# A change to a kernel

A Trainium2 kernel in raw Bass. Each change is traced through the code before it is run; then its result is given, and at the end why.

## The inputs

From the reference program:

~~~python
D_MODEL = 2048
BATCH = 1
SEQ = 256
DEPTH = 2
N_META = 16
N_A = DEPTH // 2
N_B = DEPTH - N_A
HG_KDIM = 128
HG_HEADS = D_MODEL // HG_KDIM
HG_FDIM = HG_HEADS * HG_KDIM
HG_VDIM = D_MODEL // HG_HEADS
CHUNK = 64
FOX_HEADS = 16
FOX_HDIM = D_MODEL // FOX_HEADS
Q_BLOCK = 128
EPS = 1e-6
MASK_VALUE = -1e30
DEPTH_2 = 1
D_MIX = D_MODEL
CONV_CH = D_MIX // 2
HEAD_DIM = 64
N_Q_HEADS = (D_MIX - CONV_CH) // HEAD_DIM
N_KV_HEADS = 2
GQA_GROUP = N_Q_HEADS // N_KV_HEADS
ATTN_CH = N_Q_HEADS * HEAD_DIM
KV_CH = N_KV_HEADS * HEAD_DIM
IN_COLS = 2 * CONV_CH + ATTN_CH + 2 * KV_CH
CONV_K = 31
WINDOW = 128
BLOCK = 128
ROT_DIM = HEAD_DIM // 4
ROPE_THETA = 500000.0
N_KEYS = 128
N_EXPERTS = N_KEYS * N_KEYS
PEER_HEADS = 8
PEER_KEY_DIM = 256
PEER_HALF = PEER_KEY_DIM // 2
PEER_TOPK = 16
PEER_CHUNK = 128
_drawn_inputs = setup_inputs
def setup_inputs(seed=0):
    out = dict(first_inputs(seed))
    for name, value in second_inputs(seed + 1).items():
        if name != "x":
            out[name + "_2"] = value
    return out
def setup_inputs(seed=0):
    import zlib
    import numpy as np
    out = dict(_drawn_inputs(seed))
    spreads = {}
    factors = {'gamma_lb': 3.989,
     'a_out_norm': 2.921,
     'kv_norm': 5.494,
     'fox_b_f': 3.08,
     'fox_k_norm': 7.097,
     'b_norm': 5.394,
     'b_q_norm': 7.122,
     'norm1_g_2': 9.299,
     'conv_ln_g_2': 28.96,
     'conv_ln_b_2': 30.04,
     'q_norm_g_2': 31.841,
     'k_norm_g_2': 32.836,
     'attn_sinks_2': 57.656,
     'norm2_g_2': 21.488,
     'b_in_2': 8.0,
     'conv_dw_b_2': 8.0}
    for name, (base, spread) in spreads.items():
        noise = np.random.default_rng([zlib.crc32(name.encode()), seed]).standard_normal(out[name].shape)
        drawn = base * np.exp(spread * noise) if base else spread * noise
        out[name] = __import__('jax').numpy.asarray(drawn.astype(out[name].dtype))
    for name, factor in factors.items():
        out[name] = (out[name] * factor).astype(out[name].dtype)
    return out
~~~

## The kernel

This version passes the check below. Parts that the changes do not touch are left out, as marked.

~~~python
from contextlib import ExitStack
import numpy as np
import concourse.bass as bass
from concourse import mybir
ALU = mybir.AluOpType
ACT = mybir.ActivationFunctionType
F32 = mybir.dt.float32
F32R = mybir.dt.float32r
BF16 = mybir.dt.bfloat16
U32 = mybir.dt.uint32
I32 = mybir.dt.int32
AX_X = mybir.AxisListType.X
P = 128
D = 2048
KT = D // P
META = 16
SEQ = 256
L = META + SEQ
# ... lines 19 to 28 left out
TOPK = 16
# ... lines 30 to 43 left out
TILES = T_PEERQ + 2 * PEER_HEADS
SUBKEYS = 128
SEGS = 2
SEG = SUBKEYS // SEGS
T_U = [TILES + 2 * SEG * n for n in range(SEGS)]
T_V = [t + SEG for t in T_U]
TILES_ALL = TILES + 2 * SUBKEYS
STEP = 8
PARAMS = {}
# ... lines 53 to 60 left out
CONSTS = {}
# ... lines 62 to 72 left out
def constants():
    c = np.zeros((P, N_CONSTS), np.float32)
    def put(name, a):
        at, n = CONSTS[name]
# ... lines 77 to 83 left out
    for base in (0, HD):
# ... lines 85 to 117 left out
def static(v):
    return isinstance(v, int)
def need(eng, sem, value):
    if not static(value) or value > 0:
        eng.wait_ge(sem, value)
def within(i, n):
    return not static(i) or 0 <= i < n
class Chain:
    def __init__(self, eng, sem):
        self.eng, self.sem, self.base, self.n = eng, sem, 0, 0
    def link(self, ins):
        ins.then_inc(self.sem, 1)
        self.n += 1
        self.eng.wait_ge(self.sem, self.base + self.n)
    def run(self, body, full, count, tail):
        for i in range(full + 1):
            before = self.n
            body(i)
        per = self.n - before
        total = self.base + self.n
        with self.eng.Fori(full + 1, count) as i:
            self.base, self.n = total + (i - (full + 1)) * per, 0
            body(i)
            assert self.n == per
        self.base, self.n = total + (count - full - 1) * per, 0
        for i in range(count, count + tail):
            body(i)
class Named:
    pass
class Tile:
    def __init__(self, base, i, s):
        self.q = (base + s) % 4
        self.m = i + (base + s) // 4
        self.n = 4 * self.m + self.q
    def next(self):
        t = Tile.__new__(Tile)
        t.q = (self.q + 1) % 4
        t.m = self.m + (self.q == 3)
        t.n = self.n + 1
        return t
def build(nc, hT_in, params_in, consts_in, masks_in, pos_in, keys_in, w_in, u_in, v_in, out):
    with ExitStack() as ctx:
        def sem(name):
            return ctx.enter_context(nc.semaphore(name))
        def tensor(stack, name, shape, dt=F32, **kw):
            return stack.enter_context(nc.sbuf_tensor(name, shape, dt, **kw))
        params = tensor(ctx, "params", [P, N_PARAMS])
        consts = tensor(ctx, "consts", [P, N_CONSTS])
        rinv = tensor(ctx, "rinv", [P, L])
# ... lines 167 to 171 left out
        whi = tensor(ctx, "whi", [P, 4, D // 2], F32R)
        wlo = tensor(ctx, "wlo", [P, 4, D // 2], F32R)
        hT = tensor(ctx, "hT", [P, KT, L])
        xb = (tensor(ctx, "xb_hi", [P, KT, L], F32R), tensor(ctx, "xb_lo", [P, KT, L], F32R))
        innermost = ExitStack()
        xa = (tensor(innermost, "xa_hi", [P, KT, L], F32R), tensor(innermost, "xa_lo", [P, KT, L], F32R))
        bank = [ctx.enter_context(nc.psum_tensor(f"bank{i}", [P, 512], F32)) for i in range(8)]
# ... lines 179 to 182 left out
                tensor(st, "g_" + name, [P, L]) for name in ("qr", "fr", "vr", "zr", "qs", "fg", "kk", "zs", "sq_q",
                                                             "sq_f", "sq_z", "logf", "cum", "dmid", "dlast", "e_mid",
                                                             "e_nmid", "e_cum", "e_last", "qi", "ki", "qe", "ks",
                                                             "osq", "lnv", "rn", "on", "mm"))
# ... lines 187 to 219 left out
        with ExitStack() as st:
# ... lines 221 to 231 left out
            with ExitStack() as s2:
                c.side = tensor(s2, "c_side", [P, 8, SEQ])
# ... lines 234 to 241 left out
            c.stat = tensor(st, "c_stat", [P, 2, 16])
            c.posi = tensor(st, "c_posi", [P, SEQ], I32)
        innermost.close()
        e = Named()
# ... lines 246 to 268 stand in the diff
            r.keys = tensor(st, "r_keys", [P, 2 * PEER_HEADS, P])
            r.qT = tensor(st, "r_qT", [P, SEQ])
            r.work = tensor(st, "r_work", [P, GROUPS, SEQ])
            r.top = tensor(st, "r_top", [P, GROUPS, 2, TOPK])
# ... lines 273 to 283 left out
        def par(name, j=0, n=1, rows=P):
            at = PARAMS[name][0]
            return params[0:rows, bass.ds(at + j, n)]
        def con(name, rows=P):
            at, n = CONSTS[name]
            return consts[0:rows, at:at + n]
        token_at = {nc.scalar: 0, nc.vector: 0, nc.gpsimd: 0}
        def lone(eng):
            token_at[eng] = (token_at[eng] + 1) % 8
            k = 8 * list(token_at).index(eng) + token_at[eng]
            if eng is nc.scalar:
                eng.activation(token[:, k:k + 1], con("one"), ACT.Copy)
            elif eng is nc.vector:
                eng.memset(token[:, k:k + 1], 0.0)
            else:
                eng.tensor_tensor(token[:, k:k + 1], con("one"), con("one"), ALU.add)
        def at3(t, j, cols=slice(None)):
            return t[:, bass.ds(j, 1), cols]
        def one3(ap):
            return ap.rearrange("p (a n) -> p a n", a=1)
# ... lines 304 to 306 left out
        w_lo_done = [sem("w_lo_done0"), sem("w_lo_done1")]
        halves_done = sem("halves_done")
        evacuated = sem("evacuated")
# ... lines 310 to 323 left out
        def split_hi(act, t):
            act.wait_ge(w_loaded[t.q], 16 * t.m + 16)
            for half in range(2):
                need(act, halves_done, 2 * t.n + half - 3)
                act.activation(whi[:, (2 * t.q + half) % 4, :], raw[:, t.q, half * 1024:(half + 1) * 1024],
                               ACT.Copy).then_inc(w_hi_done, 1)
        def split_lo(eng, t, half):
            eng.wait_ge(w_hi_done, 2 * t.n + half + 1)
            slot = (2 * t.q + half) % 4
            eng.tensor_tensor(wlo[:, slot, :], raw[:, t.q, half * 1024:(half + 1) * 1024],
                              whi[:, slot, :].bitcast(F32), ALU.subtract).then_inc(w_lo_done[half], 1)
        def project(te, t, x, cols, skipped=0):
            n = cols.stop - cols.start
            need(te, evacuated, t.n - 1 - skipped)
            ps = bank[t.q % 2][:, 0:n]
            for half in range(2):
                te.wait_ge(w_lo_done[half], t.n + 1)
                if static(t.n) and t.n in FIRST:
                    te.wait_ge(x_split, SPLITS[t.n] - (8 if half == 0 else 0))
                slot = (2 * t.q + half) % 4
                for k in range(8):
                    kk = half * 8 + k
                    hi, lo = whi[:, slot, k * P:(k + 1) * P], wlo[:, slot, k * P:(k + 1) * P]
# ... lines 347 to 349 left out
                last.then_inc(halves_done, 1)
        def landed(eng, t):
            eng.wait_ge(halves_done, 2 * t.n + 2)
# ... lines 353 to 363 left out
        def out_tensor(te, ch, spec):
            base, x, cols, _, _, _ = spec
            n = cols.stop - cols.start
            if base not in FIRST:
                te.wait_ge(x_split, SPLITS[base])
            def body(i):
                for s in range(4):
                    project(te, Tile(base, i, s), x, slice(0, n))
            ch.run(body, 0, KT // 4, 0)
            te.wait_ge(sq_added, ADDED_BEFORE[base] + KT)
            te.wait_ge(root_done, {T_AOUT: 1, T_BOUT: 2, T_WOUT: 3}[base])
            te.matmul(SUM[:, 0:n], con("ones"), root[:, 0:n], start=True, stop=True).then_inc(sum_done, 1)
        def out_scalar(act, ch, spec):
            base, _, cols, gain, y, _ = spec
            n = cols.stop - cols.start
            def body(i):
                for s in range(4):
# ... lines 381 to 383 left out
                    if within(j - 1, KT):
                        act.wait_ge(evacuated, t.n)
# ... lines 386 to 395 left out
            act.wait_ge(sum_done, SUM_BEFORE[base] + 1)
# ... lines 397 to 400 left out
        def out_vector(ve, ch, spec, halves):
            base, _, cols, gain, y, nroot = spec
            n = cols.stop - cols.start
            def body(i):
                for s in range(4):
                    j, t = out_steps(base, i, s)
                    if within(j - 1, KT):
                        ve.wait_ge(halves_done, 2 * t.n)
                        ve.tensor_tensor(at3(hT, j - 1, cols), one3(bank[(t.q + 3) % 4 % 2][:, 0:n]),
                                         at3(hT, j - 1, cols), ALU.add).then_inc(evacuated, 1)
# ... lines 411 to 413 left out
                    if within(j - 1, KT):
                        ve.wait_ge(x_hi_done, SPLITS[base] + j)
                        ve.scalar_tensor_tensor(at3(y[1], j - 1, slice(0, n)), at3(hT, j - 1, cols),
                                                par(gain, j - 1), at3(y[0], j - 1, slice(0, n)).bitcast(F32),
                                                ALU.mult, ALU.subtract).then_inc(x_split, 1)
                        ve.wait_ge(sq_done, SQ_BEFORE[base] + j)
                        if static(j) and j == 1:
                            ins = ve.tensor_copy(root[:, 0:n], sq2[:, 0, 0:n])
                        else:
                            ve.wait_ge(sq_added, ADDED_BEFORE[base] + j - 1)
# ... lines 424 to 427 left out
            ve.wait_ge(w_lo_done[0], base + 1)
            ch.run(body, 1, 4, 1)
            ve.wait_ge(root_done, ROOT_AFTER[base])
            ve.reciprocal(rinv[:, 0:n], root[:, 0:n]).then_inc(rinv_done, 1)
        ROOT_AFTER = {T_AOUT: 2, T_BOUT: 3, T_WOUT: 4}
        def out_pool(po, ch, spec, halves):
            base = spec[0]
            def body(i):
                for s in range(4):
                    for half in halves:
                        split_lo(po, Tile(base, i, s).next(), half)
# ... lines 439 to 462 left out
        B_VT, B_KT, B_AT, B_DS, B_O = bank[3], bank[4], bank[5], bank[6], bank[7]
# ... lines 464 to 471 left out
        def hgrn_tensor(te, ch):
# ... lines 473 to 480 left out
            def body(h):
# ... lines 482 to 485 left out
                if within(h - 2, HEADS):
                    te.wait_ge(osq_done, h - 1)
                    te.matmul(SUM[:, 0:L], con("ones"), g.osq[:], start=True, stop=True).then_inc(osum_done, 1)
                if within(p, HEADS):
                    te.wait_ge(evacuated, 4 * p + 3)
# ... lines 491 to 493 left out
                    te.transpose(B_VT[0:META, 2 * P:3 * P], g.vr[:, 0:META], con("ident")).then_inc(vT_done, 1)
# ... lines 495 to 509 left out
                if within(p, HEADS):
# ... lines 511 to 516 left out
                    for chs in ((0, 1, 3), (2, 4)):
                        for c_ in chs:
                            cs, rows, n = span(c_)
                            if c_ < NCH:
                                ds = te.matmul(B_DS[:, c_ * P:(c_ + 1) * P], g.kst[rows, n, :], g.v[rows, n, :],
# ... lines 522 to 693 left out
            def body(h):
                for s in range(4):
                    split_lo(po, Tile(T_HGRN, h, s).next(), 1)
# ... lines 697 to 704 left out
            def body(i):
                for u in range(2):
                    h = 2 * i + u
                    if within(h, HEADS):
                        project(te, Tile(T_KV, i, 2 * u), xa, cols_all)
                        project(te, Tile(T_KV, i, 2 * u + 1), xa, cols_all)
                        te.wait_ge(ksq_done, h + 1)
                        need(te, krn_done, h)
                        if static(h) and h == 0:
                            te.wait_ge(root_done, 2)
                        te.matmul(SUM[:, 0:L], con("ones"), f.ksq[:], start=True, stop=True).then_inc(ksum_done, 1)
# ... lines 716 to 791 left out
            def body(i):
                for s in range(4):
                    split_lo(po, Tile(T_KV, i, s).next(), 1)
# ... lines 795 to 943 left out
            def body(i):
                for u in range(2):
                    h = 2 * i + u
                    if within(h, HEADS):
                        split_lo(po, Tile(T_QZ, i, 2 * u).next(), 1)
                    if within(h - 1, HEADS):
                        need(po, scores_done, h - 1)
                        po.tensor_tensor(f.LA[:], f.LF[:], con_onehot(h - 1).broadcast_to([P, SEQ]), ALU.mult).then_inc(aug_done, 1)
                        need(po, pt_done, h - 1)
                        po.tensor_copy(one3(f.vs[:]), at3(f.vT, h - 1)).then_inc(vs_done, 1)
                    if within(h, HEADS):
                        split_lo(po, Tile(T_QZ, i, 2 * u + 1).next(), 1)
                    if static(h) and h == HEADS:
                        break
# ... lines 958 to 970 left out
            def body(i):
                for s in range(4):
                    project(te, Tile(T_CONV, i, s), xb, slice(0, SEQ))
            ch.run(body, 0, CONV_T // 2, 0)
        def conv_scalar(act, ch):
            def body(i):
                for u in range(2):
                    j = 2 * i + u
                    if within(j, CONV_T):
                        split_hi(act, Tile(T_CONV, i, 2 * u).next())
                    if within(j - 1, CONV_T):
                        act.wait_ge(evacuated, Tile(T_CONV, i, 2 * u).n)
                        need(act, hconv_done, j - 1)
                        act.activation(c.sg[:], c.gr[:], ACT.Sigmoid, bias=par("b_in", CONV_T + j - 1))\
                            .then_inc(csig_done, 1)
                    if within(j, CONV_T):
                        split_hi(act, Tile(T_CONV, i, 2 * u + 1).next())
                    if within(j - 1, CONV_T):
                        side_products(act, j)
# ... lines 990 to 1058 left out
            def body(i):
                for s in range(4):
                    for half in range(2):
                        split_lo(po, Tile(T_CONV, i, s).next(), half)
                    if s % 2 and within(2 * i + s // 2 - 1, CONV_T):
                        side_sum(po, 2 * i + s // 2)
# ... lines 1065 to 1148 left out
        def swa_scalar(act, ch):
            for s in range(NSLOT + 6):
# ... lines 1151 to 1171 left out
                if s == 3:
                    act.wait_ge(S.mean, 1)
                    act.activation(c.mu[:], B_TB[:, 0:SEQ], ACT.Copy, scale=1.0 / (CONV_T * P)).then_inc(S.mu, 1)
# ... lines 1175 to 1187 left out
                if s - 2 in CONV_SLOTS:
                    k = CONV_SLOTS.index(s - 2)
                    act.wait_ge(S.cm, k + 1)
                    act.activation(xa[0][:, k, 0:SEQ], c.cm[:], ACT.Copy).then_inc(x_hi_done, 1)
# ... lines 1192 to 1205 left out
                if 0 <= j < NQ:
                    act.wait_ge(evacuated, T_SWQ + j + 1)
# ... lines 1208 to 1223 left out
                if s in CONV_SLOTS:
# ... lines 1225 to 1227 left out
                    act.activation(c.ar[:], c.kr[:], ACT.Ln, bias=con("one")).then_inc(S.cy, 1)
                j = s - 8
                if 0 <= j < NQ:
                    act.wait_ge(S.m, j + 1)
                    act.activation(xa[0][:, CONV_T + j, 0:SEQ], c.mm[:], ACT.Copy).then_inc(x_hi_done, 1)
        CONV_SLOTS = [6 + k for k in range(CONV_T)]
        def swa_vector(ve, ch):
            xcount = [0]
            def lo_part(tile_k, src):
                xcount[0] += 1
                ve.wait_ge(x_hi_done, SPLITS[T_CONV] + xcount[0])
                ve.tensor_tensor(xa[1][:, tile_k, 0:SEQ], src, xa[0][:, tile_k, 0:SEQ].bitcast(F32),
                                 ALU.subtract).then_inc(x_split, 1)
            for s in range(NSLOT + 6):
                t = Tile(T_SWK, 0, s)
                if s == 0:
# ... lines 1244 to 1246 left out
                    ve.tensor_tensor(c.gr[:], proj_ps(tp, SEQ), rinv[:, 0:SEQ], ALU.mult).then_inc(evacuated, 1)
# ... lines 1248 to 1260 left out
                if s == 1:
                    landed(ve, Tile(T_SWK, 0, 0))
                    ve.tensor_tensor(c.kr[:], proj_ps(Tile(T_SWK, 0, 0), SEQ), rinv[:, 0:SEQ], ALU.mult)\
                        .then_inc(evacuated, 1)
# ... lines 1265 to 1268 left out
                if s == 2:
                    landed(ve, Tile(T_SWV, 0, 0))
                    ve.tensor_tensor(c.vr[:], proj_ps(Tile(T_SWV, 0, 0), SEQ), rinv[:, 0:SEQ], ALU.mult)\
                        .then_inc(evacuated, 1)
# ... lines 1273 to 1277 left out
                if 0 <= j < NQ:
# ... lines 1279 to 1281 left out
                    ve.tensor_tensor(c.qr[:], proj_ps(tq, SEQ), rinv[:, 0:SEQ], ALU.mult).then_inc(evacuated, 1)
# ... lines 1283 to 1307 left out
                if s == 3:
# ... lines 1309 to 1311 left out
                    ve.tensor_tensor(c.cv[:], c.cv[:], one3(c.mu[:]).broadcast_to([P, CONV_T, SEQ]),
                                     ALU.subtract).then_inc(S.cen, 1)
# ... lines 1314 to 1355 left out
        def rotary(ve, ch, src, dst, done):
            ve.tensor_tensor(dst[:], src[:], c.cos[:], ALU.mult)
            ch.link(ve.tensor_tensor(c.t1[:], B_RO[:, 0:SEQ], c.sin[:], ALU.mult))
            ve.tensor_tensor(dst[:], dst[:], c.t1[:], ALU.add).then_inc(done, 1)
# ... lines 1360 to 1373 left out
        def route_tensor(te, ch):
            te.wait_ge(rinv_done, 3)
            def body(i):
                for s in range(4):
                    j, t = 4 * i + s, Tile(T_PEERQ, i, s)
                    if within(j, 16):
                        project(te, t, xb, slice(0, SEQ))
                    if within(j - 1, 16):
                        te.wait_ge(evacuated, t.n)
                        need(te, R.top, j - 2)
                        for n in range(2):
                            last = te.matmul(one3(B_SUB[(s - 1) % 2][:, n * P:(n + 1) * P]),
                                             r.qT[:, n * P:(n + 1) * P], at3(r.keys, j - 1), start=True, stop=True)
                        last.then_inc(R.sub, 1)
                    if static(j) and j == 16:
                        break
            ch.run(body, 1, 4, 1)
        def route_scalar(act, ch):
            def body(i):
# ... lines 1393 to 1398 stand in the diff
            def head(h):
                for n in range(GROUPS):
                    cand3 = r.cand[:, n, :].rearrange("p (a b) -> p a b", a=TOPK)
                    last = ve.tensor_tensor(
                        cand3, r.top[:, n, 0, :].rearrange("p (a b) -> p a b", b=1).broadcast_to([P, TOPK, TOPK]),
                        r.top[:, n, 1, :].rearrange("p (a b) -> p a b", a=1).broadcast_to([P, TOPK, TOPK]), ALU.add)
# ... lines 1405 to 1410 left out
                iota = con("iota")[:, 0:TOPK].rearrange("p (a b) -> p a b", a=1).broadcast_to([P, TOPK, TOPK])
                for w in range(2):
                    for n in range(GROUPS):
                        last = ve.tensor_tensor(
                            r.oh[:, n, :, :],
                            r.cf[:, w, n, :].rearrange("p (a b) -> p a b", b=1).broadcast_to([P, TOPK, TOPK]),
# ... lines 1417 to 1428 left out
            def body(i):
                for s in range(4):
                    j, t = 4 * i + s, Tile(T_PEERQ, i, s)
                    if within(j, 16):
                        landed(ve, t)
                        need(ve, R.sub, j)
                        ve.tensor_tensor(r.qT[:], proj_ps(t, SEQ), rinv[:, 0:SEQ], ALU.mult).then_inc(evacuated, 1)
# ... lines 1436 to 1453 left out
            ve.tensor_tensor(g4, g4, rs.broadcast_to([P, GROUPS * PEER_HEADS, TOPK]), ALU.mult).then_inc(R.soft, 1)
            ve.wait_ge(R.soft, 3)
        def top16(ve, ch, src, val, idx, tile=None):
# ... lines 1457 to 1467 left out
            if tile is None:
# ... lines 1469 to 1474 left out
        def route_pool(po, ch):
            po.wait_ge(w_lo_done[0], T_PEERQ + 1)
            def body(i):
                for s in range(4):
                    for half in range(2):
                        split_lo(po, Tile(T_PEERQ, i, s).next(), half)
# ... lines 1481 to 1487 stand in the diff
        STEPS = SEQ // STEP
        def slots_tensor(te, ch):
            te.wait_ge(R.soft, 3)
            te.wait_ge(R.top, 16)
            for w, src in enumerate((e.e1, e.e2, e.gate)):
                for n in range(GROUPS):
                    last = te.transpose(bank[3 + w // 2][:, (w % 2 * GROUPS + n) * P:(w % 2 * GROUPS + n + 1) * P],
                                        src[:, n, :], con("ident"))
            last.then_inc(slots_tr, 1)
        def slots_scalar(act, ch):
# ... lines 1498 to 1618 stand in the diff
            te.wait_ge(evacuated, T_V[g_] - g_ * SEG)
            for b in range(8):
                te.matmul(bank[b][:].rearrange("p (a b) -> p a b", a=2), zeros_l, xb[0][:, 0:2, 0:SEQ], start=True,
                          stop=False)
            def body(i):
                for s in range(4):
                    j, t = 4 * i + s, Tile(T_V[g_], i, s)
                    te.wait_ge(coef_split, j + 1 + g_ * SEG)
                    final = static(j) and j == SEG - 1
                    for half in range(2):
                        te.wait_ge(w_lo_done[half], t.n + 1)
                        slot = (2 * t.q + half) % 4
                        for k in range(8):
                            kk = half * 8 + k
                            ps = bank[kk // 2][:, kk % 2 * SEQ:(kk % 2 + 1) * SEQ]
                            hi, lo = whi[:, slot, k * P:(k + 1) * P], wlo[:, slot, k * P:(k + 1) * P]
                            te.matmul(ps, hi, e.coef_hi[:, s % 2, :], start=False, stop=False)
# ... lines 1636 to 1638 left out
                        last.then_inc(halves_done, 1)
            ch.run(body, 0, SEG // 4 - 1, 1)
        def down_scalar(act, ch, g_):
            def coef_hi(j, b):
                act.activation(one3(e.coef_hi[:, b, :]), at3(e.coef, j), ACT.Copy).then_inc(coef_hi_done, 1)
            act.wait_ge(coef_done, SEG * (g_ + 1))
            coef_hi(0, 0)
            def body(i):
                for s in range(4):
                    j, t = 4 * i + s, Tile(T_V[g_], i, s)
                    if within_all(t.next(), i):
                        split_hi(act, t.next())
                    if within(j + 1, SEG):
                        act.wait_ge(halves_done, 2 * t.n)
                        lone(act)
                        coef_hi(j + 1, (s + 1) % 2)
            ch.run(body, 0, SEG // 4 - 1, 1)
        def down_vector(ve, ch, g_):
            def coef_lo(j, b):
                ve.wait_ge(coef_hi_done, j + 1 + g_ * SEG)
                ve.tensor_tensor(one3(e.coef_lo[:, b, :]), at3(e.coef, j), one3(e.coef_hi[:, b, :].bitcast(F32)),
                                 ALU.subtract).then_inc(coef_split, 1)
            coef_lo(0, 0)
            def body(i):
# ... lines 1663 to 1676 stand in the diff
        def _(sp):
            sp.dma_start(params[:], params_in).then_inc(inputs_in, 16)
            sp.dma_start(consts[:], consts_in).then_inc(inputs_in, 16)
            for k in range(4):
                sp.dma_start(hT[:, 4 * k:4 * k + 4, :], hT_in[:, 4 * k:4 * k + 4, :]).then_inc(inputs_in, 16)
                if k == 0:
                    sp.dma_start(raw[:, 0, :], w_in[0]).then_inc(w_loaded[0], 16)
            sp.dma_start(g.mask[:], masks_in[:, 0:TAB_H]).then_inc(inputs_in, 16)
            for q in range(1, 4):
                sp.dma_start(raw[:, q, :], w_in[q]).then_inc(w_loaded[q], 16)
            def weights(n0, n1, source):
                def load(q, m):
                    n = 4 * m + q
                    for half in range(2):
                        sp.wait_ge(w_lo_done[half], n - 3)
                    sp.dma_start(raw[:, q, :].rearrange("p (a b) -> p a b", a=1),
# ... lines 1693 to 1696 left out
                if n1 // 4 > n0 // 4:
                    with sp.Fori(n0 // 4, n1 // 4) as m:
                        for q in range(4):
                            load(q, m)
                for n in range(n1 // 4 * 4, n1):
                    load(n % 4, n // 4)
            weights(4, TILES, lambda n: w_in[bass.ds(n, 1)].rearrange("a p c -> p a c"))
            for g_ in range(SEGS):
                weights(T_U[g_], T_V[g_],
                        lambda n: u_in[bass.ds(n - T_U[g_] + g_ * SEG, 1)].rearrange("a p c -> p a c"))
                weights(T_V[g_], T_V[g_] + SEG, lambda n: v_in[:, bass.ds(n - T_V[g_] + g_ * SEG, 1), :])
            for b in range(8):
                sp.wait_ge(flushed, 8 * (SEGS - 1) + b + 1)
                sp.dma_start(out[:, 2 * b:2 * b + 2, :], hT[:, 2 * b:2 * b + 2, cols_q]).then_inc(stored, 16)
            sp.wait_ge(stored, 16 * 8)
        @block.tensor
        def _(te):
            ch = Chain(te, pool_chain)
            te.wait_ge(preset, 1)
            hgrn_tensor(te, ch)
            out_tensor(te, ch, OUT[0])
            kv_tensor(te, ch)
            qz_tensor(te, ch)
            out_tensor(te, ch, OUT[1])
            conv_tensor(te, ch)
            swa_tensor(te, ch)
# ... lines 1723 to 1731 stand in the diff
        def _(act):
            ch = Chain(act, act_chain)
            hgrn_scalar(act, ch)
            out_scalar(act, ch, OUT[0])
# ... lines 1736 to 1740 left out
            act.dma_start(c.mask[:], masks_in[:, TAB_H + MASK_F:]).then_inc(masks_c, 16)
            act.dma_start(c.posi[:], pos_in.partition_broadcast(P)).then_inc(masks_c, 16)
            conv_scalar(act, ch)
            swa_scalar(act, ch)
# ... lines 1745 to 1753 stand in the diff
        def _(ve):
            ch = Chain(ve, dve_chain)
            hgrn_vector(ve, ch)
# ... lines 1757 to 1762 left out
            conv_vector(ve, ch)
            ve.wait_ge(masks_c, 32)
            swa_vector(ve, ch)
# ... lines 1766 to 1774 stand in the diff
            hgrn_pool(po, ch)
            out_pool(po, ch, OUT[0], (1,))
            kv_pool(po, ch)
            qz_pool(po, ch)
            out_pool(po, ch, OUT[1], (1,))
            conv_pool(po, ch)
# ... lines 1781 to 1790 stand in the diff
    a = {k: np.asarray(v) for k, v in inputs.items()}
    def cols(v):
        return v.reshape(-1, P).T
    def tiles(w):
        n = w.shape[1] // P
        return w.reshape(KT, P, n, P).transpose(2, 1, 0, 3).reshape(n, P, D)
# ... lines 1797 to 1815 left out
    def put(name, v):
        at, n = PARAMS[name]
# ... lines 1818 to 1853 left out
~~~

## The check

Each version is built for the chip and then run in the instruction-level simulator with its race detector on. The run must end, and the outputs must be finite and agree with the reference within bounds. A version can fail by a data race, a semaphore race, a deadlock, NaN or inf, wrong values, a read of memory that it has not written, or a refusal by the build. The simulator fills memory that was never written with NaN and refuses most reads of bytes that still belong to an earlier tile.

## Change 1, to the kernel above

~~~diff
--- before.py
+++ after.py
@@ -246,23 +246,26 @@
         e.slots = tensor(ctx, "e_slots", [P, 2, SEQ], BF16)
         e.slot_gate = root[:, 0:SEQ]
         e.gates = tensor(ctx, "e_gates", [P, 3, SEQ], BF16)
-        e.iota = tensor(ctx, "e_iota", [P, SUBKEYS], BF16)
+        SPREAD_BYTES = STEP * (SUBKEYS + SUBKEYS // 2 + 4 * SEG)
         with ExitStack() as st:
-            e.row = tensor(st, "e_row", [P, 2, STEP, SUBKEYS], BF16)
-            e.one = tensor(st, "e_one", [P, 2, STEP, SEG], BF16)
-            e.col = tensor(st, "e_col", [P, 2, 3, STEP, SEG], BF16)
-            e.rest = tensor(st, "e_rest", [P, 2, SEQ])
+            e.iota_rep = tensor(st, "e_iota_rep", [P, SUBKEYS, STEP], BF16)
+            e.row = tensor(st, "e_row", [P, 2, SUBKEYS, STEP], BF16)
+            e.one = tensor(st, "e_one", [P, 2, SEG, STEP], BF16)
+            e.col = tensor(st, "e_col", [P, 2, 3, SEG, STEP], BF16)
+            with ExitStack() as s2:
+                e.hid = tensor(s2, "e_hid", [P, 2, SEQ])
+                e.act = tensor(s2, "e_act", [P, 2, SEQ])
+            with ExitStack() as s2:
+                e.coef_hi = tensor(s2, "e_coef_hi", [P, 2, SEQ], F32R)
+                e.coef_lo = tensor(s2, "e_coef_lo", [P, 2, SEQ], F32R)
+            with ExitStack() as s2:
+                e.rest = tensor(s2, "e_rest", [P, 2, SEQ])
         with ExitStack() as st:
-            e.hid = tensor(st, "e_hid", [P, 2, SEQ])
-            e.act = tensor(st, "e_act", [P, 2, SEQ])
-            e.coef_hi = tensor(st, "e_coef_hi", [P, 2, SEQ], F32R)
-            e.coef_lo = tensor(st, "e_coef_lo", [P, 2, SEQ], F32R)
-        with ExitStack() as st:
-            st.enter_context(nc.sbuf_tensor("e_skip", [P, STEP * (SUBKEYS + 4 * SEG) + 2 * SEQ], F32))
+            st.enter_context(nc.sbuf_tensor("e_skip", [P, SPREAD_BYTES + 4 * SEQ], F32))
             e.coef = tensor(st, "e_coef", [P, SEG, SEQ])
         r = Named()
         with ExitStack() as st:
-            st.enter_context(nc.sbuf_tensor("r_skip", [P, STEP * (SUBKEYS + 4 * SEG) + 2 * SEQ], F32))
+            st.enter_context(nc.sbuf_tensor("r_skip", [P, SPREAD_BYTES + 4 * SEQ], F32))
             e.e1 = tensor(st, "e_e1", [P, GROUPS, SLOTS])
             e.e2 = tensor(st, "e_e2", [P, GROUPS, SLOTS])
             e.gate = tensor(st, "e_gate", [P, GROUPS, SLOTS])
@@ -1393,6 +1396,8 @@
                 for s in range(4):
                     split_hi(act, Tile(T_PEERQ, i, s).next())
             ch.run(body, 0, 4, 0)
+            for j in range(UP_FIRST[0]):
+                split_hi(act, Tile(T_U[0], j // 4, j % 4).next())
             act.wait_ge(R.soft, 1)
             act.activation(e.gate[:], e.gate[:], ACT.Exp).then_inc(R.soft, 1)
         def route_vector(ve, ch):
@@ -1481,7 +1486,7 @@
             ch.run(body, 0, 4, 0)
         slots_tr, slots_in = sem("slots_tr"), sem("slots_in")
         one_set, cols_set = sem("one_set"), sem("cols_set")
-        rows_set, spread, spread_in = sem("rows_set"), sem("spread"), sem("spread_in")
+        spread, spread_in = sem("spread"), sem("spread_in")
         gelu_done, coef_done = sem("gelu_done"), sem("coef_done")
         coef_hi_done, coef_split = sem("coef_hi_done"), sem("coef_split")
         flushed, stored = sem("flushed"), sem("stored")
@@ -1498,121 +1503,177 @@
             act.wait_ge(slots_tr, 1)
             act.activation(e.slots[:], bank[3][:].rearrange("p (a b) -> p a b", a=2), ACT.Copy)
             act.activation(e.slot_gate, bank[4][:, 0:SEQ], ACT.Copy).then_inc(slots_in, 1)
-        def spread_tensor(te, ch, g_):
-            def body(i):
-                for b in range(2):
-                    q = 2 * i + b + g_ * STEPS
-                    te.wait_ge(rows_set, q + 1)
-                    te.wait_ge(cols_set, q + 1)
-                    need(te, spread_in, q - 1)
-                    if g_ and static(i) and i == 0:
-                        te.wait_ge(flushed, 8 * g_)
-                    for k in range(STEP):
-                        ps = bank[3 + b][:, k * SEG:(k + 1) * SEG]
-                        for w in range(3):
-                            last = te.matmul(ps, e.row[:, b, k, :], e.col[:, b, w, k, :], start=(w == 0), stop=(w == 2))
-                    last.then_inc(spread, 1)
-            ch.run(body, 0, STEPS // 2, 0)
-        def spread_vector(ve, ch, g_):
-            ve.wait_ge(slots_in, 1)
-            if g_:
-                ve.wait_ge(halves_done, 2 * (T_V[g_ - 1] + SEG))
-            if g_ == 0:
-                ve.tensor_copy(e.iota[:], con("iota"))
-                ch.link(ve.tensor_copy(e.gates[:, 0, :], e.slot_gate))
-                ch.link(ve.tensor_tensor(e.rest[:, 0, :], e.slot_gate, e.gates[:, 0, :], ALU.subtract))
-                ch.link(ve.tensor_copy(e.gates[:, 1, :], e.rest[:, 0, :]))
-                ch.link(ve.tensor_tensor(e.rest[:, 1, :], e.rest[:, 0, :], e.gates[:, 1, :], ALU.subtract))
-                ch.link(ve.tensor_copy(e.gates[:, 2, :], e.rest[:, 1, :]))
-            def body(i):
-                for b in range(2):
-                    q = 2 * i + b
-                    need(ve, spread, q + g_ * STEPS - 1)
-                    need(ve, cols_set, q + g_ * STEPS - 1)
-                    ve.tensor_tensor(e.one[:, b, :, :], mine_of(g_), per_token(e.slots[:, 1, bass.ds(q * STEP, STEP)]),
-                                     ALU.is_equal).then_inc(one_set, 1)
-                    ve.tensor_tensor(e.row[:, b, :, :],
-                                     e.iota[:].rearrange("p (a b) -> p a b", a=1).broadcast_to([P, STEP, SUBKEYS]),
-                                     e.slots[:, 0, bass.ds(q * STEP, STEP)].rearrange("p (a b) -> p a b", b=1)
-                                     .broadcast_to([P, STEP, SUBKEYS]), ALU.is_equal)
-                    ve.wait_ge(one_set, q + 1 + g_ * STEPS)
-                    ve.tensor_tensor(e.col[:, b, 0, :, :], e.one[:, b, :, :],
-                                     per_token(e.gates[:, 0, bass.ds(q * STEP, STEP)]), ALU.mult).then_inc(rows_set, 1)
-            ch.run(body, 0, STEPS // 2, 0)
-        def per_token(ap):
-            return ap.rearrange("p (a b) -> p a b", b=1).broadcast_to([P, STEP, SEG])
-        def mine_of(g_):
-            return e.iota[:, g_ * SEG:(g_ + 1) * SEG].rearrange("p (a b) -> p a b", a=1)\
-                .broadcast_to([P, STEP, SEG])
-        def spread_pool(po, ch, g_):
-            def body(i):
-                for b in range(2):
-                    q = 2 * i + b
-                    po.wait_ge(one_set, q + 1 + g_ * STEPS)
-                    for w in (1, 2):
-                        last = po.tensor_tensor(e.col[:, b, w, :, :], e.one[:, b, :, :],
-                                                per_token(e.gates[:, w, bass.ds(q * STEP, STEP)]), ALU.mult)
-                    last.then_inc(cols_set, 1)
-            ch.run(body, 0, STEPS // 2, 0)
-        def spread_scalar(act, ch, g_):
-            if g_:
-                act.wait_ge(coef_split, SEG * g_)
-            def body(i):
-                for b in range(2):
-                    q = 2 * i + b
-                    act.wait_ge(spread, q + g_ * STEPS + 1)
-                    lone(act)
-                    act.activation(e.coef[:, :, bass.ds(q * STEP, STEP)],
-                                   bank[3 + b][:].rearrange("p (c e) -> p e c", c=STEP), ACT.Copy)\
-                        .then_inc(spread_in, 1)
-            ch.run(body, 0, STEPS // 2, 0)
+        AHEAD = 12
+        S_BANKS = (bank[3], bank[4])
+        UP_BANKS = (0, 1, 2, 5)
+        def up_ps(j, s=None):
+            if s is not None or j < 8:
+                half = 0 if s is not None else j // 4
+                b = UP_BANKS[j % 4 if s is None else s]
+            else:
+                b, half = 6 + (j - 8) // 2, j % 2
+            return bank[b][:, half * SEQ:(half + 1) * SEQ]
+        UP_FIRST = (3, 0)
+        STEPS_A_TILE = 4
+        def steps_of(g_, j):
+            k = j - UP_FIRST[g_]
+            return range(k * STEPS_A_TILE, (k + 1) * STEPS_A_TILE) if 0 <= k < STEPS // STEPS_A_TILE else ()
+        def late_of(g_, j):
+            start = UP_FIRST[g_] + STEPS // STEPS_A_TILE
+            done = lambda i: 0 if i < start else min(4 * (i - start + 1), i)
+            return range(done(j - 1), done(j))
+        def spread_step(te, g_, q):
+            b, at = q % 2, q + g_ * STEPS
+            te.wait_ge(cols_set, at + 1)
+            need(te, spread_in, at - 1)
+            if g_ and q < 2:
+                te.wait_ge(flushed, 8 * (g_ - 1) + 4 + b)
+            for k in range(STEP):
+                ps = S_BANKS[b][:, k * SEG:(k + 1) * SEG]
+                for w in range(3):
+                    last = te.matmul(ps, e.row[:, b, :, k], e.col[:, b, w, :, k], start=(w == 0), stop=(w == 2))
+            last.then_inc(spread, 1)
+        def up_project(te, t, ps):
+            for half in range(2):
+                te.wait_ge(w_lo_done[half], t.n + 1)
+                slot = (2 * t.q + half) % 4
+                for k in range(8):
+                    kk = half * 8 + k
+                    hi, lo = whi[:, slot, k * P:(k + 1) * P], wlo[:, slot, k * P:(k + 1) * P]
+                    te.matmul(ps, hi, xb[0][:, kk, 0:SEQ], start=(kk == 0), stop=False)
+                    te.matmul(ps, hi, xb[1][:, kk, 0:SEQ], start=False, stop=False)
+                    last = te.matmul(ps, lo, xb[0][:, kk, 0:SEQ], start=False, stop=(kk == KT - 1))
+                last.then_inc(halves_done, 1)
         def up_tensor(te, ch, g_):
-            te.wait_ge(spread_in, STEPS * (g_ + 1))
-            def body(i):
+            for j in range(16):
+                if j == UP_FIRST[0] and g_ == 0:
+                    slots_tensor(te, ch)
+                t = Tile(T_U[g_], j // 4, j % 4)
+                if j >= AHEAD:
+                    te.wait_ge(evacuated, T_U[g_] - g_ * SEG + j - AHEAD + 1)
+                elif g_:
+                    b = UP_BANKS[j % 4] if j < 8 else 6 + (j - 8) // 2
+                    te.wait_ge(flushed, 8 * (g_ - 1) + b + 1)
+                elif j < 2:
+                    te.wait_ge(evacuated, t.n - 1)
+                up_project(te, t, up_ps(j, j % 4 if j >= AHEAD else None))
+                for q in steps_of(g_, j):
+                    spread_step(te, g_, q)
+            with te.Fori(4, SEG // 4) as i:
                 for s in range(4):
-                    project(te, Tile(T_U[g_], i, s), xb, slice(0, SEQ), g_ * SEG)
-            ch.run(body, 0, SEG // 4, 0)
+                    t = Tile(T_U[g_], i, s)
+                    te.wait_ge(evacuated, t.n - g_ * SEG - 3)
+                    up_project(te, t, up_ps(0, s))
+        def spread_in_of(act, g_, q):
+            act.wait_ge(spread, q + g_ * STEPS + 1)
+            act.activation(e.coef[:, :, q * STEP:(q + 1) * STEP],
+                           S_BANKS[q % 2][:].rearrange("p (c e) -> p e c", c=STEP), ACT.Copy).then_inc(spread_in, 1)
+        def gelu(act, g_, j, b):
+            act.wait_ge(evacuated, T_U[g_] - g_ * SEG + j + 1)
+            need(act, coef_done, j - 1 + g_ * SEG)
+            act.activation(e.act[:, b, :], e.hid[:, b, :], ACT.Gelu).then_inc(gelu_done, 1)
         def up_scalar(act, ch, g_):
+            for j in range(16):
+                if j == UP_FIRST[0] and g_ == 0:
+                    slots_scalar(act, ch)
+                if g_ or j >= UP_FIRST[0]:
+                    split_hi(act, Tile(T_U[g_], j // 4, j % 4).next())
+                if j == 0 and g_:
+                    act.wait_ge(coef_split, SEG * g_)
+                for q in steps_of(g_, j):
+                    spread_in_of(act, g_, q)
+                for k in late_of(g_, j):
+                    gelu(act, g_, k, k % 2)
             def body(i):
                 for s in range(4):
                     j, t = 4 * i + s, Tile(T_U[g_], i, s)
                     if within(j, SEG):
                         split_hi(act, t.next())
-                    if within(j - 1, SEG):
-                        act.wait_ge(evacuated, t.n - g_ * SEG)
-                        need(act, coef_done, j - 2 + g_ * SEG)
-                        act.activation(e.act[:, (s + 1) % 2, :], e.hid[:, (s + 1) % 2, :], ACT.Gelu)\
-                            .then_inc(gelu_done, 1)
+                    act.wait_ge(evacuated, t.n - g_ * SEG)
+                    need(act, coef_done, j - 2 + g_ * SEG)
+                    act.activation(e.act[:, (s + 1) % 2, :], e.hid[:, (s + 1) % 2, :], ACT.Gelu)\
+                        .then_inc(gelu_done, 1)
                     if static(j) and j == SEG:
                         break
-            ch.run(body, 0, SEG // 4, 1)
+            with act.Fori(4, SEG // 4) as i:
+                body(i)
+            body(SEG // 4)
+        def operands(ve, g_, q):
+            b, at = q % 2, q + g_ * STEPS
+            now = slice(q * STEP, (q + 1) * STEP)
+            need(ve, spread, at - 1)
+            ve.tensor_tensor(e.one[:, b, :, :], e.iota_rep[:, g_ * SEG:(g_ + 1) * SEG, :],
+                             per_column(e.slots[:, 1, now], SEG), ALU.is_equal).then_inc(one_set, 1)
+            ve.tensor_tensor(e.row[:, b, :, :], e.iota_rep[:], per_column(e.slots[:, 0, now], SUBKEYS), ALU.is_equal)
+            ve.wait_ge(one_set, at + 1)
+            for w in range(3):
+                last = ve.tensor_tensor(e.col[:, b, w, :, :], e.one[:, b, :, :], per_column(e.gates[:, w, now], SEG),
+                                        ALU.mult)
+            last.then_inc(cols_set, 1)
+        def per_column(ap, n):
+            return one3(ap).broadcast_to([P, n, STEP])
+        def gate_parts(ve, ch):
+            ve.wait_ge(slots_in, 1)
+            ve.tensor_copy(e.iota_rep[:], con("iota").rearrange("p (a b) -> p a b", b=1)
+                           .broadcast_to([P, SUBKEYS, STEP]))
+            ch.link(ve.tensor_copy(e.gates[:, 0, :], e.slot_gate))
+            ch.link(ve.tensor_tensor(e.rest[:, 0, :], e.slot_gate, e.gates[:, 0, :], ALU.subtract))
+            ch.link(ve.tensor_copy(e.gates[:, 1, :], e.rest[:, 0, :]))
+            ch.link(ve.tensor_tensor(e.rest[:, 1, :], e.rest[:, 0, :], e.gates[:, 1, :], ALU.subtract))
+            ch.link(ve.tensor_copy(e.gates[:, 2, :], e.rest[:, 1, :]))
+        def both_lo(ve, t):
+            for half in range(2):
+                split_lo(ve, t, half)
+        def hidden(ve, g_, j):
+            ve.wait_ge(halves_done, 2 * (T_U[g_] + j + 1))
+            need(ve, gelu_done, j - 1 + g_ * SEG)
+            ve.tensor_tensor(e.hid[:, j % 2, :], up_ps(j, j % 4 if j >= AHEAD else None), rinv[:, 0:SEQ],
+                             ALU.mult).then_inc(evacuated, 1)
+        def gated(ve, g_, j):
+            ve.wait_ge(gelu_done, j + 1 + g_ * SEG)
+            ve.tensor_tensor(at3(e.coef, j), one3(e.act[:, j % 2, :]), at3(e.coef, j), ALU.mult)\
+                .then_inc(coef_done, 1)
         def up_vector(ve, ch, g_):
-            ve.wait_ge(w_lo_done[0], T_U[g_] + 1)
-            ve.wait_ge(spread_in, STEPS * (g_ + 1))
+            if g_ == 0:
+                gate_parts(ve, ch)
+            else:
+                for q in steps_of(g_, 0)[:2]:
+                    operands(ve, g_, q)
+                flush(ve, g_ - 1)
+            for j in range(16):
+                steps, late = steps_of(g_, j), late_of(g_, j)
+                for q in steps[:2]:
+                    if q >= 2 or g_ == 0:
+                        operands(ve, g_, q)
+                if g_ or j >= UP_FIRST[0]:
+                    both_lo(ve, Tile(T_U[g_], j // 4, j % 4).next())
+                for q in steps[2:]:
+                    operands(ve, g_, q)
+                for n, k in enumerate(late):
+                    if n == 0:
+                        ve.wait_ge(spread_in, STEPS * (g_ + 1))
+                    hidden(ve, g_, k)
+                    if n:
+                        gated(ve, g_, k - 1)
+                if late:
+                    gated(ve, g_, late[-1])
             def body(i):
                 for s in range(4):
                     j, t = 4 * i + s, Tile(T_U[g_], i, s)
-                    if within(j - 1, SEG):
-                        ve.wait_ge(halves_done, 2 * t.n)
-                        need(ve, gelu_done, j - 2 + g_ * SEG)
-                        ve.tensor_tensor(e.hid[:, (s + 1) % 2, :], bank[(t.q + 3) % 4 % 2][:, 0:SEQ], rinv[:, 0:SEQ],
-                                         ALU.mult).then_inc(evacuated, 1)
+                    ve.wait_ge(halves_done, 2 * t.n)
+                    need(ve, gelu_done, j - 2 + g_ * SEG)
+                    ve.tensor_tensor(e.hid[:, (s + 1) % 2, :], up_ps(0, (s + 3) % 4), rinv[:, 0:SEQ],
+                                     ALU.mult).then_inc(evacuated, 1)
                     if within(j, SEG):
-                        split_lo(ve, t.next(), 0)
-                    if within(j - 1, SEG):
-                        ve.wait_ge(gelu_done, j + g_ * SEG)
-                        ve.tensor_tensor(at3(e.coef, j - 1), one3(e.act[:, (s + 1) % 2, :]), at3(e.coef, j - 1),
-                                         ALU.mult).then_inc(coef_done, 1)
+                        both_lo(ve, t.next())
+                    ve.wait_ge(gelu_done, j + g_ * SEG)
+                    ve.tensor_tensor(at3(e.coef, j - 1), one3(e.act[:, (s + 1) % 2, :]), at3(e.coef, j - 1),
+                                     ALU.mult).then_inc(coef_done, 1)
                     if static(j) and j == SEG:
                         break
-            ch.run(body, 0, SEG // 4, 1)
-        def lo_pool(po, ch, base, count):
-            def body(i):
-                for s in range(4):
-                    t = Tile(base, i, s).next()
-                    if within_all(t, i):
-                        split_lo(po, t, 1)
-            ch.run(body, 0, count // 4 - 1, 1)
+            with ve.Fori(4, SEG // 4) as i:
+                body(i)
+            body(SEG // 4)
         def within_all(t, i):
             return not static(i) or t.n < TILES_ALL
         def down_tensor(te, ch, g_):
@@ -1663,14 +1724,15 @@
                 for s in range(4):
                     j, t = 4 * i + s, Tile(T_V[g_], i, s)
                     if within_all(t.next(), i):
-                        split_lo(ve, t.next(), 0)
+                        both_lo(ve, t.next())
                     if within(j + 1, SEG):
                         coef_lo(j + 1, (s + 1) % 2)
             ch.run(body, 0, SEG // 4 - 1, 1)
+        def flush(ve, g_):
             ve.wait_ge(halves_done, 2 * (T_V[g_] + SEG))
             for b in range(8):
                 h2 = hT[:, 2 * b:2 * b + 2, cols_q]
-                ve.wait_ge(flushed, 8 * g_)
+                need(ve, flushed, 8 * g_)
                 ve.tensor_tensor(h2, bank[b][:].rearrange("p (a b) -> p a b", a=2), h2, ALU.add).then_inc(flushed, 1)
         IN_ALL = 16 * 7
         @block.sync
@@ -1723,9 +1785,7 @@
             out_tensor(te, ch, OUT[2])
             te.wait_ge(masks_r, 16)
             route_tensor(te, ch)
-            slots_tensor(te, ch)
             for g_ in range(SEGS):
-                spread_tensor(te, ch, g_)
                 up_tensor(te, ch, g_)
                 down_tensor(te, ch, g_)
         @block.scalar
@@ -1745,9 +1805,7 @@
             out_scalar(act, ch, OUT[2])
             act.dma_start(r.keys[:], keys_in).then_inc(masks_r, 16)
             route_scalar(act, ch)
-            slots_scalar(act, ch)
             for g_ in range(SEGS):
-                spread_scalar(act, ch, g_)
                 up_scalar(act, ch, g_)
                 down_scalar(act, ch, g_)
         @block.vector
@@ -1766,9 +1824,9 @@
             out_vector(ve, ch, OUT[2], (0,))
             route_vector(ve, ch)
             for g_ in range(SEGS):
-                spread_vector(ve, ch, g_)
                 up_vector(ve, ch, g_)
                 down_vector(ve, ch, g_)
+            flush(ve, SEGS - 1)
         @block.gpsimd
         def _(po):
             ch = Chain(po, pool_chain)
@@ -1781,10 +1839,9 @@
             swa_pool(po, ch)
             out_pool(po, ch, OUT[2], (1,))
             route_pool(po, ch)
-            for g_ in range(SEGS):
-                spread_pool(po, ch, g_)
-                lo_pool(po, ch, T_U[g_], SEG)
-                lo_pool(po, ch, T_V[g_], SEG)
+            for j in range(UP_FIRST[0]):
+                for half in range(2):
+                    split_lo(po, Tile(T_U[0], j // 4, j % 4).next(), half)
 def kernel(**inputs):
     import concourse.bacc as bacc
     from concourse.bass_utils import run_bass_kernel_spmd
~~~

### Trace

1. Diff by hunk.
   - Layout: `e.iota` goes. `e.iota_rep`, `e.row`, `e.one` and `e.col` get STEP innermost. hid/act, coef_hi/coef_lo and rest share one 4 KiB range. The skips become `SPREAD_BYTES + 4 * SEQ`.
   - `route_scalar`: three `split_hi` for T_U+1..T_U+3 before the softmax.
   - Semaphores: `rows_set` removed.
   - Spread and up: merged per tile. Up tiles use banks 0, 1, 2, 5, 6, 7 (half banks for the first 12); spread uses banks 3 and 4. All low splits from j=3 move to the Vector engine.
   - Down: `both_lo` on the Vector engine; `flush` becomes a separate function.
   - Drivers: `slots_*` and `spread_*` calls go. Pool keeps only the splits for T_U+1..T_U+3.

2. Space and skips. iota_rep is 128\*8\*2 = 2048 B, row 4096, one 2048, col 6144: 14336 B. SPREAD_BYTES = 8\*(128+64+256) = 3584 floats = 14336 B. The shared range is 4096 B = 4\*SEQ floats, so `e.coef` and the router buffers start just past it. The top moves up 4096 B and `e.iota` gives 256 B back. Params, consts and the other phases are left out, so no total can be formed.

3. Does hid/coef_hi sharing race? Down's first `coef_hi(0, 0)` follows `act.wait_ge(coef_done, SEG * (g_ + 1))`, which covers all gelus and gated products. For g_=1, hidden follows `flush(ve, 0)`, which waits `2 * (T_V[0] + SEG)` halves, so every matmul reading coef_hi or coef_lo has ended. `e.rest` is last read by a linked copy before any hidden. Ordered.

4. Spread operands. `per_column(e.slots[:, 1, now], SEG)` is [P,1,8] broadcast to [P,64,8], matching `e.one[:, b]`. The matmul takes `e.row[:, b, :, k]` (128 columns, step 8) and `e.col[:, b, w, :, k]` (64). For q=0,1 nothing is needed; q=2 needs spread 1; g_=1, q=0 (at=32) needs spread 31, which is step 30's, the last reader of buffer 0. The row write has no increment, but it precedes the last col write on a FIFO engine, whose increment te awaits. Shapes and order hold.

5. `e.coef` for g_=0 covers router data. It is written after `spread`, which follows the slots transposes and the router. For g_=1, `act.wait_ge(coef_split, 64)` stands before step 0. Both closed.

6. Flush against new banks, g_=1. Bank 3 waits flushed 4, bank 4 waits 5, up tile in bank b waits b+1. Flush increments in bank order. Matches.

7. Entry of g_=0. Tile T_U (bank 0) waits evacuated T_U-1, so router tile T_U-2 is out; j=1 waits T_U, so the last is out. Fine.

8. Who increments `w_lo_done` now? Pool: `route_pool` up to T_U, then `for j in range(UP_FIRST[0])` gives T_U+1, T_U+2, T_U+3, both halves. Vector: at j=3, `both_lo(ve, Tile(T_U[0], 0, 3).next())` gives T_U+4, both halves. The semaphore is a count, so Pool's T_U+3 brings half 0 to T_U+4 and Vector's should bring it to T_U+5. The removed `ve.wait_ge(w_lo_done[0], T_U[g_] + 1)` was the handoff; `out_vector` and `route_pool` keep handoffs of that kind. Question: does anything order Pool's T_U+3 before Vector's T_U+4?

9. Waits of Vector before that increment:
   - `gate_parts`: slots_in 1, from act after slots_tr, from te after R.soft 3 and R.top 16. At j=3 te calls `slots_tensor` before `up_project`, so it has only passed tile T_U+2, whose wait is w_lo_done >= T_U+3.
   - `operands` q=0 and 1: `need(ve, spread, ...)` of -1 and 0 vanish; one_set is Vector's own.
   - `split_lo`: w_hi_done >= 2(T_U+4)+1. Act's `split_hi` for it waits halves_done >= 2(T_U+4)-3 = 2T_U+5, which is tile T_U+2's first half. For half 1 it is 2T_U+6, tile T_U+2's end.
   - w_loaded for n=T_U+4: sp waits w_lo_done >= n-3 = T_U+1.
   None needs w_lo_done T_U+4 from Pool. Pool's T_U+3 split needs only w_hi_done for T_U+3.

10. Consequence: `te.wait_ge(w_lo_done[half], t.n + 1)` for t.n=T_U+3 asks for T_U+4. It can be met by Vector's increment for T_U+4 while Pool's subtract for T_U+3 is still pending; te would then read stale wlo. Pool is normally long finished by timing, but no wait says so. Sharing one semaphore between two engines without a handoff is a semaphore race where a wait can be met by either engine's increment, as here on both halves.

11. Later splits: only Vector increments from T_U+4 onward, in order. The handoff is the only such spot.

12. PSUM half banks. For g_=0, `late_of`: j=11 gives 0..3, j=12 gives 4..7, j=13 gives 8..11, j=14 gives 12, 13, j=15 gives 14. te at j=12 waits evacuated T_U+1 (tile 0 only) and writes bank 0 columns 0:256. Vector at j=12 does `both_lo` of T_U+13, which needs halves only through tile 11, then `hidden(4)` reads bank 0 columns 256:512. Nothing orders this read with tile 12's matmuls. The Trainium skill's PSUM page says two engines on one bank and quadrant collide even on disjoint columns. For g_=1, `hidden(10)` reads bank 7 half 0 while tile 11 writes half 1; `both_lo` of tile 12 needs only tile 10 done. A second fault, if the detector works by bank.

13. Steady state. te at tile j waits evacuated for tile j-4, four banks with half 0 only; Vector's body at j evacuates j-1 from `up_ps(0, (s + 3) % 4)`. At j=16 that is tile 15, UP_BANKS[3]=5, matching te. At j=64 the static body evacuates tile 63 and ends. Gelu waits `t.n - g_ * SEG` and matches.

14. Deadlock check at j=3: te's slots need the router only; act's early splits need halves up to 2T_U+4 at most, which te gives before slots. Step 0 needs cols_set 1, from Vector after slots_in. No cycle.

15. Weighing: the missing handoff on `w_lo_done` at up tile 3 comes before the bank conflict at tile 12, and it is unordered on every schedule as far as waits go. The forecast is a semaphore race, with a PSUM bank conflict as the second candidate.

Verdict before the run: it fails with a semaphore race (chance of passing: 14 in 100).

### Result

The version failed with a semaphore race.

~~~text
SemaphoreRace: DVE (I-17517) increments semaphore 106:w_lo_done0 from 223 to 224 and is not ordered after SP (I-156)'s wait for it >= 223, which can be met by Pool (I-19495) (incremented it to 223) and also by this update: on hardware the wait may pass after either.
~~~

## Trying a fix

Steps 8 to 10 found it: Pool's 223 is tile T_U+3, DVE's 224 is T_U+4, so T_U is 219. SP's wait for 223 guards the load of T_U+7, a second victim. Vector must wait for Pool's last count on both halves before its first split.

~~~diff
--- before.py
+++ after.py
@@ -1637,4 +1637,6 @@
             if g_ == 0:
                 gate_parts(ve, ch)
+                for half in range(2):
+                    ve.wait_ge(w_lo_done[half], T_U[0] + UP_FIRST[0] + 1)
             else:
                 for q in steps_of(g_, 0)[:2]:
~~~

Vector's increments now follow all of Pool's on both semaphores, so no wait of SP or the Tensor engine can count across the handoff. No cycle arises: Pool's T_U+3 split needs only `halves_done` through tile T_U+1, which precedes the slots transposes. No space changes. The remaining risk is step 12's half banks, where `hidden` may read a bank being written at other columns; a byte-wise detector would pass it. A pass is likelier. Chance of passing: 73 in 100.

The patched version failed with a data race.

~~~text
PsumBankConflict: PSUM bank conflict (core 0): DVE READ(bank0) and the earlier PE WRITE(bank0) both use PSUM bank 0, partitions 0-31, and nothing orders them: the earlier instruction is PE instruction #12789 and engine DVE is only synchronized with PE instructions through #12749. Two engines may not access one 2048-byte PSUM bank within the same 32-partition quadrant at the same time, reads included and whether or not their bytes overlap (here partitions 0-127 on PE and 0-127 on DVE): the bank is one single-ported RAM per partition and the hardware does not arbitrate. On trn2 the NEFF runs to completion and NRT reports TRAINIUM_NC_ERROR_TYPE_PSUM_COLLISION (NRT_EXEC_COMPLETED_WITH_ERR, code 1004), a colliding read can return corrupted data and a colliding Activation or DVE write is mostly dropped; measured for every pairing of a PE write, an Activation read or write and a DVE read or write in one block, clean across quadrants and across banks. Order the two with a semaphore wait, or put them on different banks. (neuron-cc's scheduler fences such pairs, in a pass concourse does not ru
~~~

### A second try, on top of the first

The semaphore race is gone; the fault it hid is step 12's. DVE's read of bank 0 conflicts with PE instruction #12789, a write there, while DVE is synchronized only through #12749; the message is cut at its end. For g_=0, `late_of` gives tiles 4 to 7 at j=12, and they share banks with tiles 12 to 15. Tile 12 waits `j - AHEAD + 1`, so only tile 0 is out when it writes beside `hidden(4)`. Its wait must cover tile j-8: `+ 5`. The same slip stands at g_=1, j=11: `both_lo` of tile 12 proves only tile 10 done, and `hidden(10)` reads bank 7 while tile 11 fills its other half. There `hidden` must await the odd tile of the pair, as tile 11 does not depend on it.

~~~diff
--- before.py
+++ after.py
@@ -1551,5 +1551,5 @@
                 t = Tile(T_U[g_], j // 4, j % 4)
                 if j >= AHEAD:
-                    te.wait_ge(evacuated, T_U[g_] - g_ * SEG + j - AHEAD + 1)
+                    te.wait_ge(evacuated, T_U[g_] - g_ * SEG + j - AHEAD + 5)
                 elif g_:
                     b = UP_BANKS[j % 4] if j < 8 else 6 + (j - 8) // 2
@@ -1626,5 +1626,5 @@
                 split_lo(ve, t, half)
         def hidden(ve, g_, j):
-            ve.wait_ge(halves_done, 2 * (T_U[g_] + j + 1))
+            ve.wait_ge(halves_done, 2 * (T_U[g_] + (j | 1 if 8 <= j < 12 else j) + 1))
             need(ve, gelu_done, j - 1 + g_ * SEG)
             ve.tensor_tensor(e.hid[:, j % 2, :], up_ps(j, j % 4 if j >= AHEAD else None), rinv[:, 0:SEQ],
~~~

Tiles 12 to 15 now start after both halves of their bank are read, and banks 6 and 7 are read only when full. For g_=0, `hidden(4)` follows `both_lo` of tile 13, which needs only tile 11, so the new wait closes no cycle; tile 11 needs no evacuation either. Later tiles hold four banks, one tile each, and wait for the tile four back. The remaining risk is a further hidden fault in the second segment or left-out lines. Chance of passing: 79 in 100.

The patched version passed the check.

The run confirms the three edits together, in the simulator and not on a chip. The first patched run tried the handoff alone and no longer reported the semaphore race; no run tested the `+ 5` and `j | 1` hunks apart, and no message named bank 7. The patch cures both faults and gives up the overlaps of `hidden(4)` with tile 12 and of `hidden(10)` with tile 11. "Vector's increments now follow all of Pool's" is true of its up splits; `out_vector(ve, ch, OUT[2], (0,))` likely increments half 0 earlier.

## Why change 1 failed

The first message reports an update that can also meet another engine's wait and is not ordered after it. To be safe, such an update must be ordered after that wait, or after the increments that the wait counted. Before the change, `ve.wait_ge(w_lo_done[0], T_U[g_] + 1)` did so for half 0, and half 1 of the up tiles was all Pool's.

By the second message and the Trainium skill's PSUM page, two engines on one bank and quadrant need an order even at different columns. Before the change each up tile had its bank to itself, and the `evacuated` wait in `project` freed it.

By the code, a chip could be harmed too (not run). SP's DMA could overwrite `raw` while Pool reads it, and the matmuls of the tile being split could read a stale `wlo`.

The trace in hindsight. The forecast was right. Steps 8 to 10 decided it. They chose te's wait for the count T_U+4, while the message names SP's wait for the same count; the defect is the same.

Step 7 closes on thin grounds: with T_U = 219, inferred from that message, it is tile T_U-1 that sat in bank 0. What covers it is `te.wait_ge(evacuated, t.n)` at router j = 16, which asks for 219.

Step 12's second fault was real. The run after the handoff was mended stopped on a conflict in bank 0, so the detector does work by bank. The step's other case, bank 7 in the second segment, follows from the code, but no message showed it. The patched version orders both.

To carry over. When work that increments a shared counting semaphore moves from one engine to another, check on every such semaphore that the new engine's first increment of the moved work is ordered after the old engine's last one, or after each wait that it could meet in that one's place. Look among the deleted lines for a wait that gave this order. When tiles come to share a PSUM bank, check that one engine's access for any of them is ordered with the other engine's accesses for all of them, in the quadrants that both touch.
